# A change to a kernel

A Trainium2 kernel in Tile. Each change is traced through the code before it is run; then its result is given, and at the end why.

## The inputs

From the reference program:

~~~python
D_MODEL = 1024
BATCH = 1
SEQ = 1024
DEPTH = 1
DEC_BATCH = 8
DEC_SEQ = 4
PAST_LEN = 4096
PAGE_SIZE = 128
N_HEADS_A = 8
N_KV_A = 2
HD_A = 64
GROUP_A = N_HEADS_A // N_KV_A
WINDOW = 128
BLOCK = WINDOW
ROPE_THETA = 500000.0
ROPE_DIM = HD_A // 4
N_HEADS_R = 4
DK_R = 128
DV_R = 256
RET_CHUNK = 128
RET_THETA = 10000.0
D_FF = 3 * D_MODEL
CONV_W = 3
EPS = 1e-6
NEG_INF = -1e30
Q_A = N_HEADS_A * HD_A
KV_A = N_KV_A * HD_A
QK_R = N_HEADS_R * DK_R
V_R = N_HEADS_R * DV_R
D_IN = Q_A + 2 * KV_A + 2 * QK_R + 2 * V_R + 2 * D_MODEL
kernel_name = 'hybrid_swa_sink_retention_convffn_step'
_drawn_inputs = setup_inputs
def setup_inputs(seed: int = 0) -> dict:
    key = jax.random.key(seed)
    ks = jax.random.split(key, 20)
    F2 = 2 * D_FF
    def nrm(k, shape, scale):
        return jax.random.normal(k, shape, jnp.float32) * scale
    return {
        'x_prompt': nrm(ks[0], (BATCH, SEQ, D_MODEL), 1.0),
        'x_sample': nrm(ks[1], (DEC_BATCH, DEC_SEQ, D_MODEL), 1.0),
        'cache_k': nrm(ks[2], (DEPTH, DEC_BATCH, WINDOW, N_KV_A, HD_A), 1.0),
        'cache_v': nrm(ks[3], (DEPTH, DEC_BATCH, WINDOW, N_KV_A, HD_A), 1.0),
        'state_ret': nrm(ks[4], (DEPTH, DEC_BATCH, N_HEADS_R, DK_R, DV_R), 0.3),
        'state_conv': nrm(ks[5], (DEPTH, DEC_BATCH, CONV_W - 1, F2), 1.0),
        'w_in': nrm(ks[6], (DEPTH, D_MODEL, D_IN), D_MODEL ** -0.5),
        'attn_sinks': nrm(ks[7], (DEPTH, N_HEADS_A), 0.5),
        'w_a_proj': nrm(ks[8], (DEPTH, Q_A, D_MODEL), Q_A ** -0.5),
        'w_r_proj': nrm(ks[9], (DEPTH, V_R, D_MODEL), V_R ** -0.5),
        'w_o': nrm(ks[10], (DEPTH, D_MODEL, D_MODEL), D_MODEL ** -0.5),
        'g_pre_mix': 1.0 + nrm(ks[11], (DEPTH, D_MODEL), 0.05),
        'g_post_mix': 1.0 + nrm(ks[12], (DEPTH, D_MODEL), 0.05),
        'g_pre_ffn': 1.0 + nrm(ks[13], (DEPTH, D_MODEL), 0.05),
        'g_post_ffn': 1.0 + nrm(ks[14], (DEPTH, D_MODEL), 0.05),
        'w_up': nrm(ks[15], (DEPTH, D_MODEL, F2), D_MODEL ** -0.5),
        'conv_w': nrm(ks[16], (DEPTH, CONV_W, F2), CONV_W ** -0.5),
        'conv_b': nrm(ks[17], (DEPTH, F2), 0.01),
        'w_down': nrm(ks[18], (DEPTH, D_FF, D_MODEL), D_FF ** -0.5),
    }
def setup_inputs(seed=0):
    import zlib
    import numpy as np
    out = dict(_drawn_inputs(seed))
    spreads = {}
    factors = {'attn_sinks': 22.64, 'conv_b': 6.899}
    for name, (base, spread) in spreads.items():
        noise = np.random.default_rng([zlib.crc32(name.encode()), seed]).standard_normal(out[name].shape)
        drawn = base * np.exp(spread * noise) if base else spread * noise
        out[name] = __import__('jax').numpy.asarray(drawn.astype(out[name].dtype))
    for name, factor in factors.items():
        out[name] = (out[name] * factor).astype(out[name].dtype)
    return out
~~~

## The kernel

This version passes the check below. Parts that the changes do not touch are left out, as marked.

~~~python
import itertools
import numpy as np
from contextlib import ExitStack
import concourse.bass as bass
import concourse.tile as tile
from concourse import mybir
from concourse.masks import make_identity
F32 = mybir.dt.float32
F32R = mybir.dt.float32r
U32 = mybir.dt.uint32
AF = mybir.ActivationFunctionType
ALU = mybir.AluOpType
AX = mybir.AxisListType
PSUM = bass.MemoryType.PSUM
DRAM = bass.MemoryType.DRAM
P = 128
D = 1024
KD = D // P
SEQ = 1024
NB = 8
DB, DS = 8, 4
NS = DB * DS
T = NS + SEQ
SMP = 8
CHUNKS = [(0, 288), (288, 384), (672, 384)]
CTILES = [(8, 0, 1), (2, 3, 4), (5, 6, 7)]
LCHUNKS = [(0, 416), (416, 384), (800, 256)]
LTILES = [(8, 0, 1, 2), (3, 4, 5), (6, 7)]
PAST = 4096
DFF = 3072
F2 = 2 * DFF
NPAIR = DFF // P
SLICE = 4
EPS = 1e-6
NEG = -1e30
Q0, K0, V0, QR0, KR0, VR0, GR0, GA0, GM0 = (
    0, 512, 640, 768, 1280, 1792, 2816, 3840, 4864)
GAMMA = [1.0 - 2.0 ** (-5 - h) for h in range(4)]
DK_SCALE = 128.0 ** -0.5
def rows(tt):
    return NS if tt == SMP else P
def cols(tt):
    return slice(0, NS) if tt == SMP else slice(NS + P * tt, NS + P * tt + P)
def constants():
    f = np.float32
    pos = np.concatenate([np.tile(PAST + np.arange(DS), DB), np.arange(SEQ)]).astype(f)
# ... lines 47 to 55 left out
    rcos, rsin = np.cos(th).astype(f), np.sin(th).astype(f)
# ... lines 57 to 88 left out
A_SHUF = [i + 8 if i < 8 else (i - 8 if i < 16 else i) for i in range(32)]
R_SHUF = [i ^ 1 for i in range(32)]
NPRE = 3
N_T = 16
A11, A12, A22, S1, S2, S3, S4 = range(7)
PORD = (A11, A12, S2, S3, A22, S1, S4)
HW = T // 4
ROWS_A22 = [(0, NS), (NS, P), (NS + P, HW - NS - P), (2 * HW + 8, P), (2 * HW + 8 + P, P)]
ROWS_S4 = [(HW, P), (HW + P, P), (2 * HW - 8, 16)]
LASTP = [(0, 136, [(3 * HW, 8), (3 * HW + 8, P)]), (136, 128, [(3 * HW + 136, P)])]
NU = 6 * DB
UW = NU + 2 + SEQ
def trunk(ctx, tc, I, O):
    nc = tc.nc
    mult, add, sub = ALU.mult, ALU.add, ALU.subtract
    V, S, G, TE = nc.vector, nc.scalar, nc.gpsimd, nc.tensor
    ld, st = nc.sync, nc.gpsimd
    def pool(name, bufs=1, stack=None, side="right", **kw):
        if stack is not None:
            kw.update(side=side, reuse_waits="tile")
        return (stack or ctx).enter_context(tc.tile_pool(name=name, bufs=bufs, **kw))
# ... lines 110 to 113 left out
    gm_d = dram.tile([2 * KD, P, T], F32, name="gm_d")
    a_d = dram.tile([KD, P, T], F32, name="a_d")
    z_d = dram.tile([4, P, 7, 2, HW], F32, name="z_d")
    r_d = dram.tile([4, 1, P, KD, 2 * P], F32, name="r_d")
    new_d = dram.tile([2, NS, P], F32, name="new_d")
    qk_d = dram.tile([4, 2, P, T], F32, name="qk_d")
    gr_d = dram.tile([4, 2, P, T], F32, name="gr_d")
    v_d = dram.tile([4, NB + 1, P, 256], F32, name="v_d")
    x2_d = dram.tile([NB + 1, P, D], F32, name="x2_d")
    h_d = dram.tile([NPAIR, P, T], F32, name="h_d")
    t_d = dram.tile([NPAIR // 2, P, 4, 2, HW], F32, name="t_d")
    s_d = dram.tile([4, 3, P, KD, 2 * P], F32, name="s_d")
    cst = pool("cst")
    sml = pool("sml", 4)
    wraw = pool("wraw", 2)
    wsp = pool("wsp", 3)
    x_stack, t_stack, ps_stack, tr_stack, at_stack = (ExitStack() for _ in range(5))
    xpool = pool("xpool", stack=x_stack, side="left")
    tpool = pool("tpool", N_T, stack=t_stack, side="left")
    def ppool(name, bufs, stack):
        return pool(name, bufs, stack=stack, side="left", space=PSUM)
    def small_pools():
        return [ppool(n, b, ps_stack) for n, b in (("pmm", 2), ("pa", 3), ("pb", 2), ("pc1", 1))]
    pmm, pa, pb, pc1 = small_pools()
    def TT(name, shape=(P, T), dt=F32):
        return tpool.tile(list(shape), dt, name=name, tag="T")
    rt_stack, ph_stack, sm_stack = (ExitStack() for _ in range(3))
    rpool = pool("rpool", 3, stack=rt_stack)
    def RT(name):
        return rpool.tile([P, 384], F32, name=name, tag="rope")
    def pin(ins):
        tc.keep_in_program_order(ins)
    PIN = [False]
    def pinned(ins):
        if PIN[0]:
            pin(ins)
    def psum(pl, tag, dt=F32):
        return pl.tile([P, 512], dt, name="ps_" + tag, tag=tag)
    def ps_mm():
        return psum(pmm, "mm")
    def ps_a(dt=F32):
        return psum(pa, "a", dt)
    def ps_b(dt=F32):
        return psum(pb, "b", dt)
    def ps_c(dt=F32):
        return psum(pc1, "c", dt)
    def ps_8(j=0):
        return psum(p8, "mt"[j])
    def ps_t():
        return ps_8(1)
    ident = cst.tile([P, P], F32, name="ident")
    make_identity(nc, ident)
    mhalf = cst.tile([P, 16], F32, name="mhalf")
    G.memset(mhalf, -0.5)
    X = (xpool.tile([P, KD, T], F32R, name="xh"), xpool.tile([P, KD, T], F32R, name="xl"))
    def f32(ap):
        return ap.bitcast(F32)
    def ew(eng, out, in0, in1, op):
        if eng is V:
            pinned(V.scalar_tensor_tensor(out=out, in0=in0, scalar=1.0, in1=in1, op0=mult, op1=op))
        else:
            eng.tensor_tensor(out=out, in0=in0, in1=in1, op=op)
    def split(hi, lo, src, eng=None):
        pinned(S.copy(out=hi, in_=src))
        ew(eng or V, lo, src, f32(hi), sub)
    def weights(k, n, parts, where=None, eng=None, later=None):
        raw = wraw.tile([P, k, n], F32, name="w_raw", tag="raw")
        for dst, src in parts:
            ld.dma_start(out=dst(raw), in_=src)
        if where is not None:
            tag = {"tag": "T"} if where is tpool else {"bufs": 2}
            hi = where.tile([P, k, n], F32R, name="w_hiT", **tag)
            lo = where.tile([P, k, n], F32R, name="w_loT", **tag)
        else:
            hi = wsp.tile([P, k, n], F32R, name="w_hi", tag="hi")
            lo = wsp.tile([P, k, n], F32R, name="w_lo", tag="lo")
# ... lines 190 to 196 left out
    def wcols(w, c0, n, r0=0, k=KD, **kw):
        src = w[r0:r0 + k * P, c0:c0 + n].rearrange("(k p) n -> p k n", p=P)
        return weights(k, n, [(lambda r: r, src)], **kw)
    def mm3(ps, wh, wl, xh, xl, start, stop, **kw):
        TE.matmul(ps, wh, xh, start=start, stop=False, **kw)
        TE.matmul(ps, wh, xl, start=False, stop=False, **kw)
        TE.matmul(ps, wl, xh, start=False, stop=stop, **kw)
    def sample_cols(t):
        for i in range(2):
            G.tensor_copy(out=t[:, :, NS * i:NS * i + NS], in_=X[i][:, :, 0:NS])
    def actX(k, c0, n):
        return X[0][:, k, c0:c0 + n], X[1][:, k, c0:c0 + n]
    def gemm_chunk(w, act, c0, n, nk=KD, n0=0, ps=None):
        wh, wl = w
        ps = ps_mm() if ps is None else ps
        for k in range(nk):
            xh, xl = act(k, c0, n)
            mm3(ps[:, :n], wh[:, k, n0:n0 + P], wl[:, k, n0:n0 + P], xh, xl, k == 0, k == nk - 1)
        return ps[:, :n]
    def gemm(w, act, evac, nk=KD, n0=0):
        for ci, (c0, n) in enumerate(CHUNKS):
            evac(ci, c0, n, gemm_chunk(w, act, c0, n, nk, n0))
    def rsqrt_mean(ss, n, r, c, eps=EPS):
        ms = sml.tile([P, 16], F32, name="ms")
        pinned(V.tensor_scalar(out=ms[:r, :c], in0=ss, scalar1=1.0 / n, scalar2=eps, op0=mult, op1=add))
        rs = sml.tile([P, 16], F32, name="rs")
        G.tensor_tensor(out=rs[:r, :c], in0=ms[:r, :c], in1=mhalf[:r, :c], op=ALU.pow)
        return rs[:r, :c]
    def quad_sums(w, d, m, pt, kk, q, eng=None):
        eng = eng or V
        q = q[:, :, :2 * P]
        for u in range(2):
            r0, c0 = 1024 * pt + 512 * kk, (m + 4 * u) * P
            pin(ld.dma_start(out=q[:, :, u * P:u * P + P],
                             in_=w[r0:r0 + 512, c0:c0 + P].rearrange("(k p) n -> p k n", p=P)))
        a11, a12, a21, a22 = (q[:, r::2, u * P:u * P + P] for u in range(2) for r in range(2))
        ew(eng, a22, a21, a22, add)
        ew(V, a21, a11, a21, sub)
        ew(eng, a11, a22, a11, sub)
        ew(eng, a12, a12, a11, sub)
        st.dma_start(out=d[m, pt, :, 4 * kk:4 * kk + 4], in_=q)
    def down_sums(n, q, eng=None):
        quad_sums(w_down, s_d, n // 6, n // 2 % 3, n % 2, q, eng)
    def quad_weights(raw, w, d, p, c, pt):
# ... lines 241 to 249 left out
        hi = wsp.tile([P, KD, P], F32R, name="w_hi", tag="hi")
        lo = wsp.tile([P, KD, P], F32R, name="w_lo", tag="lo")
        split(hi, lo, raw)
        return hi, lo
    NSPL = [0]
    wx = {}
    def w_split(src, eng):
        NSPL[0] += 1
        if NSPL[0] % 7 == 0:
            t = wx["sum"].tile([P, 8, P], F32R, name="w7x")
        else:
            t = wsp.tile([P, 8, P], F32R, name="w7", tag=("hi", "lo")[NSPL[0] % 7 % 2])
        S.copy(out=t[:, 0:4], in_=src)
        ew(eng, t[:, 4:8], src, f32(t)[:, 0:4], sub)
        return t
    NRAW = [0]
    def pair_weights(w, c0, c1):
        r = []
        for c in (c0, c1):
            NRAW[0] += 1
            raw = (wx["raw"] if NRAW[0] % 3 == 0 else wraw).tile([P, KD, P], F32, name="w_raw", tag="raw")
            ld.dma_start(out=raw, in_=w[:, c:c + P].rearrange("(k p) n -> p k n", p=P))
            r.append(raw)
        return r[0][:, 0:4], r[0][:, 4:8], r[1][:, 0:4], r[1][:, 4:8]
    def pair_split(ws):
        a11, a12, a21, a22 = ws
        s1, s2 = [wx["sum"].tile([P, 4, P], F32, name="s%d" % q) for q in range(2)]
        yield w_split(a11, V)
        ew(V, s1, a21, a22, add)
        yield w_split(s1, V)
        ew(V, s2, s1, a11, sub)
        yield w_split(s2, V)
        yield w_split(a12, V)
        ew(V, a21, a11, a21, sub)
        yield w_split(a21, V)
        yield w_split(a22, V)
        ew(V, a12, a12, s2, sub)
        yield w_split(a12, V)
    def quad(j, r, half, a, b):
        c = (2 * j + half) * HW
        return [f32(x)[:, 4 * r:4 * r + 4, c + a:c + b] for x in X]
    def combos(j, a, b, tiles):
        b11, b12, b21, b22 = (quad(j, r, half, a, b) for r in range(2) for half in range(2))
        t2, t3, t = [x[:, :, a:b] for x in tiles]
        ew(V, t3, b22[0], b12[0], sub)
        ew(V, t, b22[1], b12[1], sub)
        ew(V, t3, t3, t, add)
        ew(V, t2, t3, b11[0], add)
        ew(V, t2, t2, b11[1], add)
        ew(V, t, b21[0], t2, sub)
        ew(V, t, t, b21[1], add)
    def t1(j, out, t2, eng):
        b22 = quad(j, 1, 1, 0, HW)
        ew(eng, out, b22[0], t2, sub)
        ew(eng, out, out, b22[1], add)
    def b12_X(j):
        c = (2 * j + 1) * HW
        return X[0][:, 0:4, c:c + HW], X[1][:, 0:4, c:c + HW]
    def xop(ex, p, j, k):
        if (p, j) in ex:
            return ex[p, j][0][:, k], ex[p, j][1][:, k]
        r, half = {A11: (0, 0), A12: (1, 0), S1: (0, 1), S4: (1, 1)}[p]
        c = (2 * j + half) * HW
        return X[0][:, 4 * r + k, c:c + HW], X[1][:, 4 * r + k, c:c + HW]
    def seven(ws, ex, bank, dst, evict, after=None, prime=False):
# ... lines 315 to 366 left out
    def load_x(dst, tt):
        return ld.dma_start(out=dst, in_=xs_in if tt == SMP else xp[tt * P:(tt + 1) * P, :])
    def to_X(src, tt, psf, qs=None):
        n, c = rows(tt), cols(tt)
        per = min(KD, 512 // n)
        for q in range(KD // per) if qs is None else qs:
            ps = psf()
            for k in range(per):
                TE.transpose(ps[:, k * n:(k + 1) * n],
                             src[:, (per * q + k) * P:(per * q + k + 1) * P], ident[:n, :n])
            v = ps[:, :per * n].rearrange("p (k t) -> p k t", k=per)
            split(X[0][:, per * q:per * q + per, c], X[1][:, per * q:per * q + per, c], v)
    def bcast(vec, name):
        t = TT(name, (P, D))
        ld.dma_start(out=t, in_=vec.partition_broadcast(P))
        return t
    def rope(ps, c0, n, mask, cosT, sinT, out):
        sh = RT("sh")
        V.stream_shuffle(sh[:, :n], ps, mask)
        t1 = RT("t1") if out is None else out
        V.tensor_tensor(out=t1[:, :n], in0=ps, in1=cosT[:, c0:c0 + n], op=mult)
        V.tensor_tensor(out=sh[:, :n], in0=sh[:, :n], in1=sinT[:, c0:c0 + n], op=mult)
        V.tensor_tensor(out=t1[:, :n], in0=t1[:, :n], in1=sh[:, :n], op=add)
        return t1[:, :n]
    def norm_load(tt):
        xt = (TT("xt", (P, D)) if tt in (SMP, 0, 1) else p0.tile([P, D], F32, name="xt", bufs=2))[:rows(tt)]
        pin(load_x(xt, tt))
        return xt
    def norm_square(xt):
        n = xt.shape[0]
        xn = p0.tile([P, D], F32, name="xn", bufs=3)[:n]
        ss = sml.tile([P, 1], F32, name="ss")[:n]
        pinned(S.activation(xn, xt, AF.Square, accum_out=ss))
        return xn, ss
    def norm_scale(xn, xt, r, g, n=slice(0, D)):
        pinned(V.scalar_tensor_tensor(out=xn[:, n], in0=xt[:, n], scalar=r, in1=g, op0=mult, op1=mult))
    def norm_in(tt, xt=None):
        n = rows(tt)
        xt = norm_load(tt) if xt is None else xt
        xn, ss = norm_square(xt)
        norm_scale(xn, xt, rsqrt_mean(ss, D, n, 1), g_pre[:n])
        PIN[0] = False
        to_X(xn, tt, ps_a)
    attp = pool("attp", 1, stack=at_stack)
    p0 = pool("p0", 1, stack=ph_stack)
    g_row = p0.tile([1, D], F32, name="g_row")
    one = p0.tile([1, P], F32, name="one")
# ... lines 414 to 417 left out
    g_pre = p0.tile([P, D], F32, name="g_pre")
# ... lines 419 to 422 left out
    kv8 = attp.tile([P, 2, 2, P], F32, name="kv8")
    kT8 = attp.tile([P, NS], F32, name="kT8")
    qs8 = attp.tile([P, 2, 4, NS], F32, name="qs8")
# ... lines 426 to 460 left out
    def q_weights(j, **kw):
        def src(c0):
            return w_in[:, c0:c0 + 64].rearrange("(k p) n -> p k n", p=P)
        return weights(KD, P, [(lambda r: r[:, :, 0:64], src(64 * j)),
                               (lambda r: r[:, :, 64:128], src(256 + 64 * j))], **kw)
    def ev_q(j):
        def ev(ci, c0, n, ps):
            t = rope(ps, c0, n, A_SHUF, acos, asin, None)
            for v in range(2):
                a, b = halves[v], halves[1 - v]
                q = qS[j][v]
                S.activation(q[a, c0:c0 + n], t[a], AF.Copy, scale=0.125)
                V.scalar_tensor_tensor(out=q[b, c0:c0 + n], in0=t[a], scalar=0.125,
                                       in1=f32(q[a, c0:c0 + n]), op0=mult, op1=sub)
                if ci == 0:
                    S.activation(qs8[a, v, j, :], t[a, 0:NS], AF.Copy, scale=0.125)
        return ev
    kS = [[TT("kS%d%d" % (s, v), dt=F32R) for v in range(2)] for s in range(2)]
    vS = [TT("vS%d" % v, (P, NB, P), F32R) for v in range(2)]
    qS = [[TT("qS%d%d" % (j, v), dt=F32R) for v in range(2)] for j in range(2)]
    vraw = TT("vraw", (P, NB, P))
    acos, asin = TT("acos"), TT("asin")
    wk, wv = [], []
    units = [(wcols(w_in, K0, P, later=wk), ev_k), (wcols(w_in, V0, P, later=wv), ev_v)]
# ... lines 485 to 491 left out
    def gain(hf):
        pin(S.copy(out=g_pre[:, hs[hf]], in_=gps[hf]))
# ... lines 494 to 514 left out
    for tt in CTILES[1]:
        norm_in(tt)
    units.append((q_weights(0, eng=G), ev_q(0)))
    units.append((q_weights(1, where=tpool, eng=G), ev_q(1)))
    for ci, (c0, n) in enumerate(CHUNKS):
        for tt in CTILES[2] if ci == 1 else ():
# ... lines 521 to 525 left out
    def AT(name, shape, dt=F32, **kw):
        return ap.tile(list(shape), dt, name=name, **kw)
# ... lines 528 to 533 left out
    V.tensor_tensor(out=dv, in0=vraw[:, 1:], in1=vraw[:, :NB - 1], op=sub)
# ... lines 535 to 546 left out
        G.tensor_copy(out=sinkc[32 * g:32 * g + 32, :], in_=sink[32 * g:32 * g + 32, g::4])
# ... lines 548 to 552 left out
    def attn_pair(jp, blk):
        c = cols(blk)
        comb = AT("comb", (P, 4, P + 1), bufs=2)
        G.tensor_copy(out=comb[:, :, P:].rearrange("p (v j) o -> p v (j o)", v=2),
                      in_=sink.rearrange("p (v a j) -> p a v j", v=2, a=2)[:, jp])
        for v in range(2):
# ... lines 559 to 566 left out
            S.copy(out=cj, in_=cur)
            V.copy_predicated(out=cj, mask=up, data=ps[:, :, :P] if blk else negt.broadcast_to([P, 2, P]))
        negm = sml.tile([P, 4], F32, name="negm")
        V.tensor_reduce(out=negm, in_=comb, axis=AX.X, op=ALU.max, negate=True)
        den = sml.tile([P, 4], F32, name="den")
# ... lines 572 to 574 left out
        V.reciprocal(out=den, in_=den)
# ... lines 576 to 582 left out
        if blk:
            pc = AT("pc", (P, 2, 4, P), F32R, bufs=2)
            for s in range(2):
                V.tensor_tensor(out=pc[:, s], in0=f32(ph[:, s]), in1=tri.broadcast_to([P, 4, P]), op=mult)
        po = ps_c().rearrange("p (v g q) -> p v g q", v=2, g=2)
        tmp = AT("pvt", (P, 2, P))
# ... lines 589 to 599 left out
    for j in range(2, 4):
        qS.append([TT("qS%d%d" % (j, v), dt=F32R) for v in range(2)])
    for blk in range(NB):
        attn_pair(0, blk)
# ... lines 604 to 606 left out
    for blk in range(NB):
        attn_pair(1, blk)
    smask, cvt, ckT = TT("smask"), TT("cvt", (P, DB, P)), TT("ckT", (P, DB * P))
    ld.dma_start(out=smask, in_=I["smask"])
    ld.dma_start(out=cvt, in_=I["cache_v"][0].rearrange("b r k d -> r b (k d)"))
# ... lines 612 to 615 left out
    for v in range(2):
        sc = TT("sc", (P, T + 1))
        lq = qs8[:, v].rearrange("p g t -> p (g t)")
        for c0, n, rhs in ((0, 512, ckT[:, 0:512]), (512, 512, ckT[:, 512:]), (SEQ, NS, kT8)):
# ... lines 620 to 622 left out
        G.tensor_copy(out=sc[:, T:], in_=sinkc[:, v:v + 1])
        negm = sml.tile([P, 1], F32, name="negm8")
        V.tensor_reduce(out=negm, in_=sc, axis=AX.X, op=ALU.max, negate=True)
        den = sml.tile([P, 4], F32, name="den")[:, :1]
        S.activation(sc, sc, AF.Exp, bias=negm, accum_out=den)
        V.reciprocal(out=den, in_=den)
        V.tensor_scalar(out=sc, in0=sc, scalar1=den, scalar2=None, op0=mult)
        pT = AT("pT", (P, DB, P), tag="pc", bufs=2)
        for q in range(2):
# ... lines 632 to 652 left out
    pq = ppool("pq", 1, ps_stack)
# ... lines 654 to 657 left out
    def quarters(t):
        return t.rearrange("p (k x) -> p k x", k=4)
    def actA(k, c0, n):
        return qS[k][0][:, c0:c0 + n], qS[k][1][:, c0:c0 + n]
    def attn_proj(mm):
        def src(r0):
            return w_a[r0:r0 + 256, 256 * mm:256 * mm + 256].rearrange("(g d) n -> d g n", d=64)
        w = weights(4, 256, [(lambda r: r[0:64], src(0)), (lambda r: r[64:128], src(256))])
        for half in range(2):
            y = p2.tile([P, T], F32, name="y_a", bufs=2)
            for c0, n in CHUNKS[1:] + CHUNKS[:1]:
                S.copy(out=y[:, c0:c0 + n], in_=gemm_chunk(w, actA, c0, n, 4, half * P, ps_a()))
            st.dma_start(out=gm_d[2 * mm + half], in_=y)
    ex1 = {}
    def x_sums(j):
        b12 = b12_X(j)
        t2, t3, t, u1 = tiles = [p2.tile([P, 4, HW], F32, name="ts%d" % q) for q in range(4)]
        combos(j, 0, HW, tiles[:3])
        t1(j, u1, t2, V)
        split(*b12, u1)
        for p, src in ((S2, t2), (S3, t3), (A22, t)):
            ex1[p, j] = [TT("ex", (P, 4, HW), F32R) for _ in range(2)]
            split(*ex1[p, j], src)
    for mm in range(4):
# ... lines 682 to 686 left out
    def ST(name, shape, dt=F32, **kw):
        return rp.tile(list(shape), dt, name=name, **kw)
    def of_half(d, j):
        return d.rearrange("i p t -> p i t")[:, :, 2 * HW * j:2 * HW * (j + 1)]
    def both(t):
        return t.rearrange("p (i c) -> p i c", i=2)
    def over(t, j):
        return t[:, 2 * HW * j:2 * HW * (j + 1)].rearrange("p (i c) -> p i c", i=1).broadcast_to([P, 2, 2 * HW])
    def post_qk(h):
        def post(j, o):
            sh = TT("sh")
            V.stream_shuffle(sh, o, R_SHUF)
            G.tensor_tensor(out=both(o), in0=both(o), in1=over(rcos, j), op=mult)
            V.tensor_tensor(out=both(sh), in0=both(sh), in1=over(rsin, j), op=mult)
            ew(G, o, o, sh, add)
            st.dma_start(out=of_half(qk_d[h], j), in_=both(o))
        return post
    def post_gate(h):
        def post(j, o):
            S.activation(o, o, AF.Silu)
            st.dma_start(out=of_half(gr_d[h], j), in_=both(o))
        return post
    def post_ga(m):
        def post(j, o):
            y = TT("ya")
            ld.dma_start(out=both(y), in_=of_half(gm_d[m:m + 2], j))
            S.activation(o, o, AF.Sigmoid)
            ew(V, o, o, y, mult)
            st.dma_start(out=of_half(a_d[m:m + 2], j), in_=both(o))
        return post
    def post_gm(m):
        def post(j, o):
            st.dma_start(out=of_half(gm_d[KD + m:KD + m + 2], j), in_=both(o))
        return post
    pairs = [(QR0 + P * h, KR0 + P * h, post_qk(h)) for h in range(4)]
    pairs += [(GR0 + 256 * h, GR0 + 256 * h + P, post_gate(h)) for h in range(4)]
    pairs += [(GA0 + m * P, GA0 + m * P + P, post_ga(m)) for m in range(0, KD, 2)]
    pairs += [(GM0 + m * P, GM0 + m * P + P, post_gm(m)) for m in range(0, KD, 2)]
    def in_ahead(n):
        ws = pair_split(pair_weights(w_in, *pairs[n][:2]))
        return itertools.chain([next(ws) for _ in range(NPRE)], ws)
    PW = [in_ahead(0)]
    def in_pair(n):
        ws, post, ops = PW[0], pairs[n][2], {}
        for j in range(2):
            o = TT("pair")
            c11, c12, c21, c22 = (o[:, HW * i:HW * i + HW] for i in range(4))
            bk = [psum(pq, "q%d" % b)[:, :HW] for b in range(3)]
            for p in (A11, S1, S2, A12, S3, A22, S4):
                t = ops[p] = next(ws) if j == 0 else ops[p]
                ps = bk[{A11: 0, A12: 0, S2: 1, S3: 1, A22: 1, S1: 2, S4: 2}[p]]
                if p == S2:
                    if n == j == 0:
                        TE.matmul(ps, t[:, 0], xop(ex1, p, j, 0)[0], start=True, stop=True)
                    S.copy(out=ps, in_=bk[0])
                for k in range(4):
                    xh, xl = xop(ex1, p, j, k)
                    mm3(ps, t[:, k], t[:, 4 + k], xh, xl, p in (A11, S1) and k == 0, k == 3,
                        skip_group_check=p not in (A11, S1))
                if p in (A12, S1, S2, A22):
                    S.copy(out={A12: c11, S1: c22, S2: c12, A22: c21}[p], in_=ps)
                elif p != A11:
                    c = c22 if p == S3 else c12
                    V.tensor_tensor(out=c, in0=ps, in1=c, op=add)
            if j == 1 and n + 1 < len(pairs):
                PW[0] = in_ahead(n + 1)
            post(j, o)
    rcos, rsin = ST("rcos", (P, T)), ST("rsin", (P, T))
    ld.dma_start(out=rcos, in_=I["rcos"])
    ld.dma_start(out=rsin, in_=I["rsin"])
    oeps = wx["sum"].tile([P, 2, 4], F32, name="oeps")
    kdec = wx["sum"].tile([P, 2, 4], F32, name="kdec")
    bm = ST("bm", (P, DB))
    for nm, t in (("oeps", oeps), ("kdec", kdec), ("bm", bm)):
        ld.dma_start(out=t, in_=I[nm])
    q8 = ST("q8", (P, 2 * NS * (DB + 1)), F32R)
    G.memset(f32(q8), 0.0)
    QD = 2 * NS + DS
    q8d = [q8[:, NS * i:NS * i + QD * DB].rearrange("p (b x) -> p b x", x=QD)[:, :, 0:DS]
           for i in range(2)]
    z8 = wx["sum"].tile([P, 4, 2, NS], F32, name="z8")
    def rep(a):
        return a.rearrange("p (o t) -> p o t", o=1).broadcast_to([P, 4, NS])
    def finish(po, n, s, h):
        ssq = sml.tile([P, 1], F32, name="ss")[:n]
        o = ST("o", (P, 256), bufs=2)[:n]
        S.activation(o, po[:n, :256], AF.Square, accum_out=ssq)
        r = rsqrt_mean(ssq, 256, n, 1, oeps[:n, s, h:h + 1])
        S.mul(o, po[:n, :256], r)
        return o
    def turn(ps, o):
        n = o.shape[0]
        for e in range(2):
            TE.transpose(ps[:, 256 + e * P:256 + e * P + n], o[:, e * P:(e + 1) * P], ident[:n, :n])
        return ps[:, 256:512].rearrange("p (e t) -> p e t", e=2)[:, :, :n]
    def sample(h):
        gS = float(GAMMA[h] ** 4)
        dm = ST("dm", (P, P), bufs=2)
        ld.dma_start(out=dm, in_=I["dmask"][:, h, 1])
        qk8 = ST("qk8", (P, 2, NS), bufs=2)
        ld.dma_start(out=qk8, in_=qk_d[h].rearrange("i p t -> p i t")[:, :, :NS])
        vs = ST("vs8", (P, 256), bufs=2)[:NS]
        ld.dma_start(out=vs, in_=v_d[h, SMP, :NS])
        r8 = ST("r8", (P, 2, P), bufs=2)
        for i in range(2):
            S.copy(out=r8[:, i, :].rearrange("p (o t) -> p o t", o=4), in_=rep(qk8[:, i]))
        v8 = ST("v8", (P, 256), F32R, bufs=2)
        S.copy(out=v8[0:32], in_=vs)
        S.copy(out=v8[64:96], in_=vs)
        V.tensor_tensor(out=v8[32:64], in0=vs, in1=f32(v8)[0:32], op=sub)
        V.tensor_tensor(out=v8[96:128], in0=vs, in1=f32(v8)[0:32], op=sub)
        ps = ps_a()
        TE.matmul(ps[:, :P], r8[:, 1, :], r8[:, 0, :], start=True, stop=True)
        TE.transpose(ps[:, P:2 * P], r8[:, 1, :], ident)
        t8 = ST("t8", (P, 2, P))
        V.tensor_tensor(out=t8[:, 0], in0=ps[:, :P], in1=dm, op=mult)
        S.mul(t8[:, 1], ps[:, P:2 * P], kdec[:, 1, h:h + 1])
        h8 = ST("h8", (P, 2, P), F32R)
        S.copy(out=h8[:, 0:2], in_=t8)
        V.tensor_tensor(out=h8[64:, 0:2], in0=t8[64:], in1=f32(h8)[64:, 0:2], op=sub)
        split(*q8d, qk8[:, 0].rearrange("p (b t) -> p b t", t=DS))
        pt = ps_b()
        po = pt[:2 * NS, :256]
        TE.matmul(po, h8[:, 0, 0:2 * NS], v8, start=True, stop=False)
        for bb in range(0, DB, 2):
            s0 = ST("s0", (P, 2, 256), bufs=2)
            ld.dma_start(out=s0, in_=I["state_ret"][0, bb:bb + 2, h].rearrange("b k e -> k b e"))
            s0s = ST("s0s", (P, 2, 2, 256), F32R)
            split(s0s[:, 0], s0s[:, 1], s0)
            for b in range(2):
                q = q8[:, 2 * NS * (bb + b):2 * NS * (bb + b + 1)]
                for s in range(2):
                    TE.matmul(po, q, s0s[:, s, b], start=False, stop=bb + b == DB - 1 and s == 1)
            pk = ps_a()
            for b in range(2):
                kb = ST("kb", (P, P), F32R, bufs=2)
                V.tensor_scalar(out=kb, in0=f32(h8)[:, 1], scalar1=bm[:, bb + b:bb + b + 1],
                                scalar2=None, op0=mult)
                TE.matmul(pk[:, 256 * b:256 * b + 256], kb, v8, start=True, stop=True)
            V.scalar_tensor_tensor(out=s0, in0=s0, scalar=gS,
                                   in1=pk.rearrange("p (b e) -> p b e", b=2), op0=mult, op1=add)
            st.dma_start(out=O["ret_sample"][0, bb:bb + 2, h].rearrange("b k e -> k b e"), in_=s0)
        os8 = ST("o", (P, 256), bufs=2)[:NS]
        S.copy(out=os8, in_=po[NS:2 * NS])
        V.tensor_tensor(out=os8, in0=po[0:NS], in1=os8, op=add)
        S.copy(out=z8[:, h], in_=turn(pt, finish(os8, NS, 1, h)))
    for h in range(4):
        in_pair(h)
        sample(h)
    in_pair(4)
    for nm in "kv":
        pin(st.dma_start(out=O[nm + "_sample"][0].rearrange("b r k d -> b r (k d)")[:, 0:P - DS, :],
                         in_=I["cache_" + nm][0].rearrange("b r k d -> b r (k d)")[:, DS:P, :]))
    ph_stack.close()
    rp = pool("rp", 1, stack=ph_stack)
    def halves_of(t):
        return t.rearrange("p (j x c) -> p j x c", j=2, x=2)
    def z_sums(h, z, j):
        b11, b12, b21, b22 = (z[:, HW * i:HW * i + HW] for i in range(4))
        t1, t2, t3, t4 = (q[:, i] for q in (ST("zt", (P, 4, HW), bufs=2),) for i in range(4))
        ew(V, t1, b12, b11, sub)
        ew(V, t3, b22, b12, sub)
        ew(V, t2, b22, t1, sub)
        ew(V, t4, b21, t2, sub)
        for i, t in enumerate((t1, t2, t3, t4)):
            st.dma_start(out=z_d[h, :, 3 + i, j], in_=t)
        if h < 3:
            st.dma_start(out=z_d[h, :, 0, j], in_=b11)
            st.dma_start(out=z_d[h, :, 1, j], in_=b21)
        st.dma_start(out=z_d[h, :, 2, j], in_=b22)
    zlast = []
    def head(h):
        gL = float(GAMMA[h] ** 128)
        dm = ST("dm", (P, P))
        ld.dma_start(out=dm, in_=I["dmask"][:, h, 0])
        gt = []
        for j in range(2):
            gt.append(TT("z"))
            ld.dma_start(out=both(gt[j]), in_=of_half(gr_d[h], j))
        g = both(gt[0])[:, :, 0:NS]
        V.tensor_tensor(out=g, in0=g, in1=z8[:, h], op=mult)
        if h == 3:
            zlast.extend(gt)
        state = sts = qk2 = None
        for tt in range(NB):
            if tt % 2 == 0:
                qk2 = ST("qk2", (P, 2, 2 * P), bufs=2)
                c = NS + P * tt
                ld.dma_start(out=qk2, in_=qk_d[h].rearrange("i p t -> p i t")[:, :, c:c + 2 * P])
            q, k = (qk2[:, i, P * (tt % 2):P * (tt % 2) + P] for i in range(2))
            raw = ST("v_raw", (P, 256), bufs=2)
            ld.dma_start(out=raw, in_=v_d[h, tt])
            vt = ST("vt", (P, 2, 256), F32R, bufs=2)
            vh, vl = vt[:, 0], vt[:, 1]
            split(vh, vl, raw)
            ps = ps_a()
            TE.matmul(ps[:, :P], k, q, start=True, stop=True)
            TE.transpose(ps[:, P:2 * P], k, ident)
            s32 = ST("s32", (P, P))
            V.tensor_tensor(out=s32, in0=ps[:, :P], in1=dm, op=mult)
            sT = ST("sT", (P, 2, P), F32R, bufs=2)
            split(sT[:, 0], sT[:, 1], s32)
            kt = ST("kt", (P, 2, P), F32R, bufs=2)
            S.mul(kt[:, 0], ps[:, P:2 * P], kdec[:, 0, h:h + 1])
            V.scalar_tensor_tensor(out=kt[:, 1], in0=ps[:, P:2 * P], scalar=kdec[:, 0, h:h + 1],
                                   in1=f32(kt)[:, 0], op0=mult, op1=sub)
            pt = ps_b()
            po = pt[:, :256]
            mm3(po, sT[:, 0], sT[:, 1], vh, vl, True, tt == 0)
            if tt:
                qs = ST("qs", (P, 2, P), F32R)
                split(qs[:, 0], qs[:, 1], q)
                mm3(po, qs[:, 0], qs[:, 1], sts[:, 0], sts[:, 1], False, True)
            pk = ps[:, 256:]
            mm3(pk, kt[:, 0], kt[:, 1], vh, vl, True, True)
            ns_ = ST("state", (P, 256), bufs=2)
            if tt:
                V.scalar_tensor_tensor(out=ns_, in0=state, scalar=gL, in1=pk, op0=mult, op1=add)
            else:
                V.tensor_copy(out=ns_, in_=pk)
            state = ns_
            if tt < NB - 1:
                sts = ST("sts", (P, 2, 256), F32R, bufs=2)
                split(sts[:, 0], sts[:, 1], state)
            else:
# ... lines 912 to 914 left out
            while a < NS + P * tt + P:
                j = a // (2 * HW)
                b = min(NS + P * tt + P, 2 * HW * (j + 1))
                g = both(gt[j])[:, :, a - 2 * HW * j:b - 2 * HW * j]
                V.tensor_tensor(out=g, in0=tr_[:, :, a - NS - P * tt:b - NS - P * tt], in1=g, op=mult)
                a = b
            if tt < 3:
                q_ = ST("zt", (P, 4, HW), bufs=2)
                down_sums(20 + h, q_, G) if tt == 2 else quad_sums(w_r, r_d, h, 0, tt, q_, G)
            if tt in (4, NB - 1):
                z_sums(h, gt[tt // 5], tt // 5)
    for h in range(4):
        head(h)
        if h < 3:
            in_pair(5 + h)
    for n in range(8, len(pairs) - 1):
        in_pair(n)
    ZP = [(r, j, half) for j in range(2) for half in range(2) for r in range(2)]
    ZN = [0, 1, 2, 3, 4, 5, 6, 7, 0, 1, 2, 3, 6, 7]
    def z_place(n):
        r, j, half = ZP[ZN[n]]
        c = (2 * j + half) * HW
        return [x[:, 4 * r:4 * r + 4, c:c + HW] for x in X]
    def load_z(n, raw):
        if n >= 2 * len(PORD):
            return
        p, j = PORD[n // 2], n % 2
        op = {A11: 0, A12: 1, S4: 2, S1: 3, S2: 4, S3: 5, A22: 6}[p]
        nk = 3 if p in (A11, A12) else 4
        ins = st.dma_start(out=raw[:, :nk], in_=z_d[:nk, :, op, j].rearrange("k p c -> p k c"))
        if n < 4:
            pin(ins)
        split(*(x[:, :nk] for x in z_place(n)), raw[:, :nk])
        if nk == 3:
            split(*(x[:, 3] for x in z_place(n)), zlast[j][:, 2 * HW * op:2 * HW * op + HW])
    in_pair(len(pairs) - 1)
    for n in range(4):
        load_z(n, ST("zt", (P, 4, HW), bufs=2) if n < 2 else TT("z_raw", (P, 4, HW)))
    ph_stack.close()
    sm_stack.close()
    ps_stack.close()
    tr = pool("tr", 1, stack=tr_stack)
    wop = pool("wop", 1, stack=ph_stack)
    gpool = pool("apool", 2, stack=ph_stack)
    p8 = ppool("p8", 4, ps_stack)
    Gr = [TT("Gr%d" % m) for m in range(KD)]
    def load_zt(n):
        load_z(n, tr.tile([P, 4, HW], F32, name="t%d" % (n % 3)))
    for n in range(4, 8):
        load_zt(n)
    def merge(m, half):
        ga = [gpool.tile([P, 2, HW], F32, name=q) for q in ("g_in", "a_in")]
        for t, d in zip(ga, (gm_d[KD + m], a_d[m])):
            ld.dma_start(out=t, in_=halves_of(d)[:, :, half])
        S.activation(ga[0], ga[0], AF.Sigmoid)
        v = halves_of(Gr[m])[:, :, half]
        V.tensor_tensor(out=v, in0=v, in1=ga[0], op=mult)
        V.tensor_tensor(out=v, in0=v, in1=ga[1], op=add)
    def z_done(p, m, j, ps):
# ... lines 974 to 976 left out
        elif p == A12:
            S.copy(out=c11, in_=ps)
        elif p == S2:
            V.tensor_tensor(out=c12, in0=ps, in1=c22, op=add)
        elif p in (S3, S1):
# ... lines 982 to 989 left out
    def merged_to_X(half):
        for j in range(2):
            c = (2 * j + half) * HW
            for k in range(KD):
                split(X[0][:, k, c:c + HW], X[1][:, k, c:c + HW], Gr[k][:, c:c + HW])
    def z_weights(n):
        return quad_weights(wraw.tile([P, KD, P], F32, name="w_raw", tag="raw"), w_r, r_d, PORD[n // 2],
                            n % 2, 0)
    wo, zb = [], {}
    wnext = z_weights(0)
    for pi, p in enumerate(PORD):
# ... lines 1001 to 1019 left out
        for m in {0: (0,), 1: (1,), 2: (2,), 3: (3, 4), 4: (5,), 5: (6,), 6: (7,)}.get(pi, ()):
            wo.append(weights(1, D, [(lambda r: r[:, 0], w_o[m * P:(m + 1) * P, :])],
                              [wop, wop, tpool, tpool, tpool, tpool, tpool, None][m]))
    merged_to_X(1)
    g_post = bcast(I["g_post_mix"][0], "g_post")
    g_ffn = bcast(I["g_pre_ffn"][0], "g_ffn")
    xs8 = TT("ms8", (P, KD, 2 * NS), F32R)
    sample_cols(xs8)
    J1B = NS + 7 * P - 3 * HW
    raws = {j: [tr.tile([P, 4, HW], F32, name="t%d" % q) for q in range(3)] for j in range(1)}
    for tt in [0, 4, SMP, 1, 2, 3, 5, 6, 7]:
        r_ = rows(tt)
        xt = TT("xt2", (P, D))[:r_]
        load_x(xt, tt)
        c = cols(tt)
        o = TT("o_t", (P, D))[:r_]
        ms = TT("m_t", (P, D))[:r_] if tt == SMP else None
        s2 = sml.tile([P, 2], F32, name="s2")[:r_]
        pss = []
        for hf in range(2):
# ... lines 1040 to 1052 left out
            S.activation(o[:, n], ps[:r_], AF.Square, accum_out=s2[:, hf:hf + 1])
            pss.append(ps)
        V.tensor_tensor(out=s2[:, 0:1], in0=s2[:, 0:1], in1=s2[:, 1:2], op=add)
        r = rsqrt_mean(s2[:, 0:1], D, r_, 1)
        for hf in range(2):
            n = slice(512 * hf, 512 * hf + 512)
            V.scalar_tensor_tensor(out=o[:, n], in0=pss[hf][:r_], scalar=r, in1=g_post[:r_, n],
                                   op0=mult, op1=mult)
        V.tensor_tensor(out=xt, in0=xt, in1=o, op=add)
        st.dma_start(out=x2_d[tt, :r_], in_=xt)
        s1 = sml.tile([P, 1], F32, name="ss")[:r_]
        S.activation(o, xt, AF.Square, accum_out=s1)
        r = rsqrt_mean(s1, D, r_, 1)
        V.scalar_tensor_tensor(out=o, in0=xt, scalar=r, in1=g_ffn[:r_], op0=mult, op1=mult)
        to_X(o, tt, ps_t)
        if tt == 3:
# ... lines 1069 to 1076 left out
    u3p.tile([P, 208], F32, name="below_u", bufs=1)
    fup = pool("fup", 2, stack=f_stack, side="left")
    ex = {(p, j): [e[:, i] for e in (epool.tile([P, 2, 4, HW], F32R, name="ex%d%d" % (p, j), tag="ex"),) for i in range(2)]
          for p, j in ((S2, 0), (S3, 0), (A22, 0), (S2, 1), (S3, 1), (A22, 1))}
    wx["sum"], wx["raw"] = wsum, u3p
    def extra(j, a, b):
        t2, t3, t = [x[:, :, a:b] for x in raws[j]]
        for p, src in ((S2, t2), (S3, t3), (A22, t)):
            split(ex[p, j][0][:, :, a:b], ex[p, j][1][:, :, a:b], src)
    fconst = fcp.tile([P, 1056], F32, name="fconst")
# ... lines 1087 to 1091 left out
    def smp(a):
        return a.rearrange("p (b t) -> p b t", t=DS)
    def u_dst(u, g, j, half):
        a = (2 * j + half) * HW
        return u[:, g, NU + 2 + max(a - NS, 0):NU + 2 + a + HW - NS]
    def u_tile(i):
        u = fup.tile([P, 2, UW], F32, name="u_ext")
        us = u[:, :, :NU].rearrange("p g (b x) -> p g b x", x=6)
        G.memset(u[:, :, NU:NU + 2], 0.0)
        for g in range(2):
            G.tensor_copy(out=us[:, g, :, 0:2], in_=csn[:, g, i, :].rearrange("p (b w) -> p b w", w=2))
        return u, us
    def evict(u, us, g, j, half, ps):
        if j == half == 0:
            S.copy(out=us[:, g, :, 2:6], in_=smp(ps[:, :NS]))
            ps = ps[:, NS:]
        S.copy(out=u_dst(u, g, j, half), in_=ps)
    ahead = {}
    def prepare(i):
        ws = pair_split(pair_weights(w_up, i * P, (NPAIR + i) * P))
        u, us = u_tile(i)
        ahead[i] = itertools.chain([next(ws) for _ in range(NPRE)], ws), u, us
    def pair(i):
        ws, u, us = ahead.pop(i)
        def after(p):
            for n in LOADS.get(p, ()):
                load_h(n)
        seven(ws, ex, lambda j, b: ps_8(j), lambda g, j, half: u_dst(u, g, j, half),
              lambda g, j, half, ps: evict(u, us, g, j, half, ps), after if i == NPAIR - 1 else None)
        return u, us
    XS = []
    for p in (A11, S1, A12, S4):
        r, half = {A11: (0, 0), A12: (1, 0), S1: (0, 1), S4: (1, 1)}[p]
        for j in range(2):
            c = (2 * j + half) * HW
            XS.append([X[s][:, 4 * r:4 * r + 4, c:c + HW] for s in range(2)])
    NH = 6 * len(PORD)
    def load_h(n):
# ... lines 1130 to 1136 left out
        else:
            src = t_d[4 * pt:4 * pt + 4, :, (S2, S3, A22, S1).index(p), j]
        nk = 3 if n in (4, 5) else 4
        raw = tr.tile([P, 4, HW], F32, name="t%d" % (n % 3))[:, :nk]
# ... lines 1141 to 1145 left out
    def conv(i, u, us):
        G.tensor_copy(out=cpr[:, :, :, i].rearrange("p w g -> p g w"), in_=u[:, :, UW - 2:UW])
# ... lines 1148 to 1150 left out
        for g in range(2):
            c = fp.tile([P, T], F32, name="c_out", bufs=3)
# ... lines 1153 to 1156 left out
            for t in (1, 0):
                V.scalar_tensor_tensor(out=c8, in0=us[:, g, :, t:t + 4], scalar=sc[t], in1=c8,
                                       op0=mult, op1=add)
                V.scalar_tensor_tensor(out=c[:, NS:], in0=u[:, g, NU + t:NU + t + SEQ], scalar=sc[t],
                                       in1=c[:, NS:], op0=mult, op1=add)
            if g == 0:
                S.activation(c, c, AF.Gelu_apprx_tanh)
# ... lines 1164 to 1172 left out
        t23, t41 = (tr.tile([P, 4, HW], F32, name="t%d" % q) for q in range(2))
# ... lines 1174 to 1180 left out
    def eight(i):
        u, us = u_tile(i)
        for g in range(2):
            w = wcols(w_up, (g * NPAIR + i) * P, P)
            for j in range(2):
                for half in range(2):
                    ps = gemm_chunk(w, actX, (2 * j + half) * HW, HW, ps=ps_8(j))
                    evict(u, us, g, j, half, ps)
        return u, us
    plain = [eight(0)]
    extra(0, 0, HW)
    raws[1] = [tr.tile([P, 4, HW], F32, name="t%d" % q) for q in range(3)]
    tmp = fp.tile([P, T], F32, name="c_out", bufs=3).rearrange("p (k x) -> p k x", k=4)
# ... lines 1194 to 1201 left out
    LOADS = {A11: (0, 1), S1: (2, 3), A12: (4, 5), S4: (6, 7)}
# ... lines 1203 to 1205 left out
    for i in range(len(plain), NPAIR):
# ... lines 1207 to 1212 left out
        if i < NPAIR - 2:
            down_sums(i - 2, tr.tile([P, 4, HW], F32, name="t2"))
        done = u
    def down_weights(p, c, pt):
        raw = (wraw if p == A11 and c == 0 else fd).tile([P, KD, P], F32, name="w_raw", tag="raw", bufs=2 if p == A11 and c == 0 else 4)
        return quad_weights(raw, w_down, s_d, p, c, pt)
# ... lines 1219 to 1227 left out
    acc = {m: fd.tile([P, T], F32, name="acc%d" % m) for m in (4, 5, 6, 7, 0, 1, 2, 3)}
    def load_x2(r0, n):
        x2 = fd.tile([P, D], F32, name="x2", bufs=3)[:n]
        src = x2_d[SMP, :NS] if r0 == 0 else x2_d.rearrange("t p d -> (t p) d")[r0 - NS:r0 - NS + n]
        ld.dma_start(out=x2, in_=src)
        return x2
    def final(r0, n, x2, end=False):
        dst = ys if r0 == 0 else O["y_prompt"][0, r0 - NS:r0 - NS + n]
        y = fp.tile([P, D], F32, name="y", tag="c_out", bufs=3)[:n]
        s2 = sml.tile([P, 2], F32, name="s2")[:n]
# ... lines 1238 to 1245 left out
        V.tensor_tensor(out=s2[:, 0:1], in0=s2[:, 0:1], in1=s2[:, 1:2], op=add)
# ... lines 1247 to 1257 left out
    def norm(n, end=False):
        for _ in range(n):
            i = rdone[0]
            rdone[0] += 1
            final(*rws[i], x2s[i], end)
            if i + 3 < len(rws):
                x2s.append(load_x2(*rws[i + 3]))
    def C(m, u, j, half):
        c = (2 * j + half) * HW
        return acc[m + 4 * u][:, c:c + HW]
    def finish(p, m, j, ps):
        c12, c22 = C(m, 0, j, 1), C(m, 1, j, 1)
        if p == A11:
            S.copy(out=c22, in_=ps)
        elif p == A12:
            S.copy(out=C(m, 0, j, 0), in_=ps)
        elif p == S2:
            V.tensor_tensor(out=c12, in0=ps, in1=c22, op=add)
        elif p in (S3, S1):
            V.tensor_tensor(out=c22, in0=ps, in1=c22, op=add)
        elif p == A22:
            V.tensor_tensor(out=C(m, 1, j, 0), in0=ps, in1=c22, op=add)
        if p in (S1, S4):
            V.tensor_tensor(out=c12, in0=ps, in1=c12, op=add)
    banks = {}
    def products(p, c, pt, js, ms=(0, 1), w=None, a=0, n=HW):
        hi, lo = down_weights(p, c, pt) if w is None else w
# ... lines 1285 to 1298 left out
    for pi, p in enumerate(PORD[:-1]):
        if p == A22:
            g_pf = fd.tile([P, D], F32, name="g_pf")
# ... lines 1302 to 1327 left out
        V.tensor_tensor(out=c12, in0=banks[1, 1, 1], in1=c12, op=add)
# ... lines 1329 to 1334 left out
_INS = ["x_prompt", "x_sample", "cache_k", "cache_v", "state_ret", "state_conv", "w_in",
        "attn_sinks", "w_a_proj", "w_r_proj", "w_o", "g_pre_mix", "g_post_mix", "g_pre_ffn",
        "g_post_ffn", "w_up", "conv_w", "conv_b", "w_down"]
_OUTS = [("y_prompt", (1, 1024, 1024)), ("y_sample", (8, 4, 1024)),
# ... lines 1339 to 1342 left out
def build(arrays):
    import concourse.bacc as bacc
    nc = bacc.Bacc("TRN2", target_bir_lowering=False, num_devices=1)
    ins = {k: nc.dram_tensor("in_" + k, a.shape, mybir.dt.from_np(a.dtype),
                             kind="ExternalInput").ap() for k, a in arrays.items()}
    outs = {k: nc.dram_tensor("out_" + k, s, F32, kind="ExternalOutput").ap() for k, s in _OUTS}
    with tile.TileContext(nc, schedule_with_timeline_sim=True) as tc:
        with ExitStack() as ctx:
            trunk(ctx, tc, ins, outs)
    return nc
def lay_in(inputs):
    a = {k: np.ascontiguousarray(inputs[k]) for k in _INS}
    w = np.concatenate([a.pop("conv_w")[0], a.pop("conv_b")])
    a["cwT"] = np.ascontiguousarray(w.reshape(4, 2, NPAIR, P).transpose(3, 1, 0, 2).reshape(P, 192))
    c = a.pop("state_conv")[0].reshape(2 * DB, 2, NPAIR, P)
    a["ctxT"] = np.ascontiguousarray(c.transpose(3, 1, 2, 0).reshape(P, 768))
    a["ckT"] = np.ascontiguousarray(a["cache_k"][0].transpose(2, 3, 0, 1).reshape(P, DB * P))
    a.update(constants())
    return a
def lay_out(got):
    got["conv_prompt"] = got["conv_pT"].reshape(P, 2, F2 // P).transpose(1, 2, 0).reshape(1, 1, 2, F2)
    got["conv_sample"] = (got["conv_sT"].reshape(P, F2 // P, 2 * DB).transpose(2, 1, 0)
                          .reshape(1, DB, 2, F2))
    return tuple(np.ascontiguousarray(got[k]) for k in
                 ("y_prompt", "y_sample", "k_prompt", "v_prompt", "ret_prompt", "conv_prompt",
                  "k_sample", "v_sample", "ret_sample", "conv_sample"))
def kernel(**inputs):
    from concourse.bass_utils import run_bass_kernel_spmd
    arrays = lay_in(inputs)
    nc = build(arrays)
    r = run_bass_kernel_spmd(nc, [{"in_" + k: a for k, a in arrays.items()}], core_ids=[0])
    return lay_out({k: r.results[0]["out_" + k] for k, _ in _OUTS})
~~~

## The check

Each version is built for the chip and then run in the instruction-level simulator with its race detector on. The run must end, and the outputs must be finite and agree with the reference within bounds. A version can fail by a data race, a semaphore race, a deadlock, NaN or inf, wrong values, a read of memory that it has not written, or a refusal by the build. The simulator fills memory that was never written with NaN and refuses most reads of bytes that still belong to an earlier tile. Tile gives a tile its slot at its first write; tiles of one tag take their slots in the order in which the code first writes them, while other ready work may be reordered; a deadlock over slots is found when the kernel is built.

## Change 1, to the kernel above

~~~diff
--- before.py
+++ after.py
@@ -725,7 +725,7 @@
     def in_ahead(n):
         ws = pair_split(pair_weights(w_in, *pairs[n][:2]))
         return itertools.chain([next(ws) for _ in range(NPRE)], ws)
-    PW = [in_ahead(0)]
+    PW, PEND = [in_ahead(0)], []
     def in_pair(n):
         ws, post, ops = PW[0], pairs[n][2], {}
         for j in range(2):
@@ -743,6 +743,8 @@
                     xh, xl = xop(ex1, p, j, k)
                     mm3(ps, t[:, k], t[:, 4 + k], xh, xl, p in (A11, S1) and k == 0, k == 3,
                         skip_group_check=p not in (A11, S1))
+                if p == S2:
+                    flush()
                 if p in (A12, S1, S2, A22):
                     S.copy(out={A12: c11, S1: c22, S2: c12, A22: c21}[p], in_=ps)
                 elif p != A11:
@@ -750,6 +752,10 @@
                     V.tensor_tensor(out=c, in0=ps, in1=c, op=add)
             if j == 1 and n + 1 < len(pairs):
                 PW[0] = in_ahead(n + 1)
+            PEND.append((post, j, o))
+    def flush():
+        while PEND:
+            post, j, o = PEND.pop(0)
             post(j, o)
     rcos, rsin = ST("rcos", (P, T)), ST("rsin", (P, T))
     ld.dma_start(out=rcos, in_=I["rcos"])
@@ -832,8 +838,10 @@
         S.copy(out=z8[:, h], in_=turn(pt, finish(os8, NS, 1, h)))
     for h in range(4):
         in_pair(h)
+        flush()
         sample(h)
     in_pair(4)
+    flush()
     for nm in "kv":
         pin(st.dma_start(out=O[nm + "_sample"][0].rearrange("b r k d -> b r (k d)")[:, 0:P - DS, :],
                          in_=I["cache_" + nm][0].rearrange("b r k d -> b r (k d)")[:, DS:P, :]))
@@ -927,6 +935,7 @@
         head(h)
         if h < 3:
             in_pair(5 + h)
+            flush()
     for n in range(8, len(pairs) - 1):
         in_pair(n)
     ZP = [(r, j, half) for j in range(2) for half in range(2) for r in range(2)]
@@ -948,6 +957,7 @@
         if nk == 3:
             split(*(x[:, 3] for x in z_place(n)), zlast[j][:, 2 * HW * op:2 * HW * op + HW])
     in_pair(len(pairs) - 1)
+    flush()
     for n in range(4):
         load_z(n, ST("zt", (P, 4, HW), bufs=2) if n < 2 else TT("z_raw", (P, 4, HW)))
     ph_stack.close()
~~~

### Trace

1. The diff, hunk by hunk.
   - `PW, PEND = [in_ahead(0)], []` adds a Python list.
   - `if p == S2: flush()` comes after the S2 matmuls into bank q1 and before the `S.copy` of c12. Every pending post runs there.
   - The end of each `j` appends `(post, j, o)` and no longer calls `post(j, o)`. This touches tag "T" through `o`, `sh` and `ya`, and DRAM `qk_d`, `gr_d`, `a_d`, `gm_d`.
   - `flush()` is added before `sample(h)`, after `in_pair(4)`, after `in_pair(5 + h)` and after the last `in_pair`. The loop `for n in range(8, len(pairs) - 1)` gets none.

2. Names and bindings. `flush` is defined after `in_pair` but before the first call at `in_pair(h)`, so the closure resolves. Its `post, j, o` are its own locals, so the caller's `j` and `o` keep their values. Each entry carries its own pair's post. Nothing is misbound.

3. Does a DRAM reader now precede its writer? `sample(h)` loads `qk_d[h]` after a flush. `head(0)` loads `gr_d[0]` from `in_pair(4)`, which is flushed. `head(h)` for h = 1..3 loads `gr_d[h]` from `in_pair(4 + h)`, also flushed. `a_d` and the upper `gm_d` are read in `merge`, after the last flush. Code order stays writer before reader everywhere.

4. Does the mid-group flush disturb PSUM? Posts use V, S, G and DMA on SBUF tiles only. Bank q1 holds S2's finished sum, later copied and extended by S3. No post names a bank, so this is harmless.

5. Which tiles of tag "T" are live in the pair phase? `N_T = 16`. `ex1[p, j]` holds two `TT("ex", ...)` for each of S2, S3, A22. `xop` has no entry for S2, S3 or A22 in its fallback dict, so both j must be present: 3 × 2 × 2 = 12 tiles. Each is read in every `in_pair` through the last. That leaves 4 slots.

6. First trip, n = 0. In j=0, `o0` is first written at S1 (`S.copy(out=c22)`); the flush at S2 finds PEND empty. In j=1, `o1` is first written at S1, then the flush runs `post(0, o0)`, whose `TT("sh")` is written by `stream_shuffle`. Live: 12 + o0 + o1 + sh = 15. The trailing flush handles `o1` with another `sh`, after which all can drain. n = 1..3 are the same.

7. Middle trips, n = 4..7. `post_gate` takes no extra tile. `head(h)` takes two "z" tiles: 12 + 2 = 14. For h < 3 these have their last reads inside `head` (`z_sums`), so they release without needing a later pair. Two pair tiles bring the count to 16 at most.

8. After `head(3)`: `zlast.extend(gt)`. In `load_z`, A11 and A12 with j = 0 and 1 (n = 0..3, since `PORD` begins A11, A12) have `nk == 3` and read `zlast[j]`. Those reads come after `in_pair(len(pairs) - 1)` in the code. Both z tiles thus stay live through pairs 8..15: 12 + 2 = 14, two slots free.

9. n = 8, whose post is `post_ga(0)`; PEND is empty on entry.
   - j=0: S1 writes `o0`, slot 15. The S2 flush does nothing. `(post, 0, o0)` is appended.
   - j=1: S1 writes `o1` with `S.copy(out=c22)`, slot 16.
   - j=1, S2: `flush()` runs `post(0, o0)`, where `y = TT("ya")` is first written by `ld.dma_start(out=both(y), ...)`. That needs a 17th slot.

10. Can any of the 16 be released first? `o0` is still read by `ew(V, o, o, y, mult)`, which needs `ya`, and by the store after it. `o1` gets its later sums, and its own post comes after `o0`'s with another `ya`. The `ex1` tiles are read by pairs 9..15, whose `o` tiles are first written after this `ya`. The z tiles are read by `load_z`, which puts A11's j=0 data into X places that the pairs still read. None can go before `ya` has a slot.

11. Could a reordering give `ya` its slot before `o1`? First writes within one tag keep code order, and `o1`'s write at S1 comes before the flush at S2. In the earlier version `o0` then `ya` made exactly 16, and both could be released without work behind `o1`'s first write, which agrees with this count.

12. Remaining places. Pairs 9..11 would repeat the shortage. The left-out parts of `head` cannot free `zlast` or `ex1`, since the printed later reads remain.

13. Weighing. Data order, bindings and PSUM hold. The slot cycle at `in_pair(8)`, j=1, is certain under the fixed first-write order: `ya` waits for a slot that only work behind `ya` releases. The forecast is a deadlock over slots, found when the kernel is built.

Verdict before the run: it deadlocks (chance of passing: 3 in 100).

### Result

The version deadlocked.

~~~text
DeadlockException: Deadlock detected!
Tile ya_7729 (needed by I-7730, InstDMACopy from kernel.py::712) is waiting for a slot of tag 'T' of pool 'tpool' (bufs=16); all of that tag's slots are held by ex_3554, ex_3555, ex_3558, ex_3559, ex_3562, ex_3563, ex_3581, ex_3582, ex_3585, ex_3586, ex_3589, ex_3590, pair_7578, pair_7687, z_7168, z_7170.
Tile ps_q0_7919 (needed by I-7922, InstMatmult from kernel.py::201) is waiting for a slot of tag 'q0' of pool 'pq' (bufs=1); all of that tag's slots are held by ps_q0_7805.
Tile ps_q2_7921 (needed by I-7934, InstMatmult from kernel.py::201) is waiting for a slot of tag 'q2' of pool 'pq' (bufs=1); all of that tag's slots are held by ps_q2_7807.
Tile w_raw_8249 (needed by I-8250, InstDMACopy from kernel.py::271) is waiting for a slot of tag 'raw' of pool 'wraw' (bufs=2); all of that tag's slots are held by w_raw_8018, w_raw_8020.
Tile w7_8024 (needed by I-8025, InstTensorCopy from kernel.py::262) is waiting for a slot of tag 'lo' of pool 'wsp' (bufs=3); all of that tag's slots are held by w7_7793, w7_7801, w7_7869.
Tile w7_8028 (needed by I-8029, InstTensorCopy from kernel.py::262) is waiting for a slot of tag 'hi' of pool 'wsp' (bufs=3); all of that tag's slots are held by w7_7797, w7_7852, w7_7885.
If the tiles on a line above must be live at the same time, raise bufs= for their tag or give some of them another tag.
  line 1382, in kernel: nc = build(arrays)
  line 1359, in build: with tile.TileContext(nc, schedule_with_timeline_sim=True) as tc:
~~~

## Trying a fix

Steps 9 to 11 found it: `ya_7729` waits on tag 'T' while 12 `ex`, two `z`, `pair_7578` and `pair_7687` hold its 16 slots. The repair must first-write `ya` before the next pair tile's S1 copy, so the deferred flush belongs after A11.

~~~diff
--- before.py
+++ after.py
@@ -744,5 +744,5 @@
                     mm3(ps, t[:, k], t[:, 4 + k], xh, xl, p in (A11, S1) and k == 0, k == 3,
                         skip_group_check=p not in (A11, S1))
-                if p == S2:
+                if p == A11:
                     flush()
                 if p in (A12, S1, S2, A22):
~~~

Posts still run after the next half's first matmuls. In pairs 8 to 11, `ex1`, the z tiles, the old `o` and `ya` make 16; the next `o` is first written at S1, after a post whose work depends on nothing later. Pairs 12 to 15 need two pair tiles, also 16. `post_qk` peaks lower. A11's bank q0 is untouched by the posts. The count is exact, so the remaining risk is an unseen user of tag "T". Chance of passing: 92 in 100.

The patched version passed the check.

The run confirms that flushing after A11 removes the slot cycle; the patched version was not run on a chip. It cures the fault, giving up the deferral past the S1 and S2 matmuls. Pair 12 is covered too. "must first-write" is too strong: another tag for `ya` would also break the cycle, if SBUF has room for it.

## Why change 1 failed

The rule comes from the stated check: tiles of one tag are first written in code order, so once every slot of the tag is held, a tile can get its slot only if some holder can be released without work behind that first write. Before the change, `post(j, o)` ran before the next half began. Its scratch tile then took the last slot and was released after the multiply, with no help from j=1.

On a chip. The build stops while the instructions are being ordered, so no program exists and nothing reaches a chip.

The trace in hindsight. Step 9 decided it, and step 11 closed the only way out by the order of first writes. The result settles that both `z` tiles and all twelve `ex` tiles are still held at that point, and that the left-out lines of `head` do not free them; `in_pair` is printed in full. Step 12's shortage in later pairs was not reached on its own; by the code it would also reach `in_pair(12)`, whose S2 flush runs pair 11's last post. The patched version moves that flush to A11 as well, so it serves both halves of every pair.

To carry over. When a change defers a post-processing step past the next tile's first write, recount every live tile of the shared tag, including long-lived ones from other phases, for the post that allocates its own scratch tile from that tag.
